# A change to a kernel

A Trainium2 kernel in Tile. Each change is traced through the code before it is run; then its result is given, and at the end why.

## The inputs

From the reference program:

~~~python
D_MODEL = 1024
BATCH = 1
SEQ = 512
DEPTH = 1
CHUNK = 128
A_GROUPS = 8
A_WIDTH = 1024
A_GROUP_DIM = A_WIDTH // A_GROUPS
N_HEADS = 8
N_KV_HEADS = 2
HEAD_DIM = 128
IDX_HEADS = 8
IDX_DIM = 64
TOPK_MAX = 256
Q_BLOCK = 128
ROPE_THETA = 500000.0
ROT_DIM = HEAD_DIM // 4
IDX_ROT_DIM = IDX_DIM // 4
D_FF = -(-8 * D_MODEL // (3 * 256)) * 256
EPS = 1e-6
NEG_INF = -1e30
IN_SIZES = (A_WIDTH, A_WIDTH, N_HEADS * HEAD_DIM, N_KV_HEADS * HEAD_DIM,
            N_KV_HEADS * HEAD_DIM, IDX_HEADS * IDX_DIM, IDX_DIM, IDX_HEADS,
            D_MODEL, D_MODEL)
IN_COLS = sum(IN_SIZES)
kernel_name = "hybrid_gated_gmlp_dsa_block"
_drawn_inputs = setup_inputs
def setup_inputs(seed: int = 0) -> dict:
    key = jax.random.key(seed)
    ks = jax.random.split(key, 24)
    f32 = jnp.float32
    nrm = lambda k_, shape, scale: jax.random.normal(k_, shape, f32) * scale
    d = D_MODEL
    x = jax.random.normal(ks[0], (BATCH, SEQ, d), f32)
    c = jax.random.normal(ks[1], (BATCH, d), f32)
    offset = jax.random.randint(ks[2], (BATCH, 1), 0, 1024, dtype=jnp.int32)
    positions = offset + jnp.arange(SEQ, dtype=jnp.int32)[None, :]
    return {
        "x": x,
        "c": c,
        "positions": positions,
        "w_ada": nrm(ks[3], (DEPTH, d, 6 * d), 0.5 * d ** -0.5),
        "b_ada": nrm(ks[4], (DEPTH, 6 * d), 0.02),
        "norm1_g": 1.0 + nrm(ks[5], (DEPTH, d), 0.02),
        "w_in": nrm(ks[6], (DEPTH, d, IN_COLS), d ** -0.5),
        "gmlp_ln_g": 1.0 + nrm(ks[7], (DEPTH, A_WIDTH), 0.02),
        "gmlp_ln_b": nrm(ks[8], (DEPTH, A_WIDTH), 0.02),
        "gmlp_w_s": nrm(ks[9], (DEPTH, A_GROUPS, CHUNK, CHUNK), 0.5 * CHUNK ** -0.5),
        "gmlp_b_s": 1.0 + nrm(ks[10], (DEPTH, A_GROUPS, CHUNK), 0.02),
        "idx_k_ln_g": 1.0 + nrm(ks[11], (DEPTH, IDX_DIM), 0.02),
        "idx_k_ln_b": nrm(ks[12], (DEPTH, IDX_DIM), 0.02),
        "w_proj_a": nrm(ks[13], (DEPTH, A_WIDTH, d), A_WIDTH ** -0.5),
        "w_proj_b": nrm(ks[14], (DEPTH, N_HEADS * HEAD_DIM, d), (N_HEADS * HEAD_DIM) ** -0.5),
        "w_out": nrm(ks[15], (DEPTH, d, d), d ** -0.5),
        "norm2_g": 1.0 + nrm(ks[16], (DEPTH, d), 0.02),
        "w_ffn_in": nrm(ks[17], (DEPTH, d, 2 * D_FF), d ** -0.5),
        "w_ffn_out": nrm(ks[18], (DEPTH, D_FF, d), D_FF ** -0.5),
        "final_norm_g": 1.0 + nrm(ks[19], (d,), 0.02),
    }
def setup_inputs(seed=0):
    import zlib
    import numpy as np
    out = dict(_drawn_inputs(seed))
    spreads = {}
    factors = {'b_ada': 2.858,
     'norm1_g': 8.0,
     'gmlp_ln_g': 8.0,
     'gmlp_ln_b': 8.0,
     'gmlp_b_s': 8.0,
     'idx_k_ln_g': 8.0,
     'idx_k_ln_b': 8.0,
     'norm2_g': 8.0,
     'final_norm_g': 2.837}
    for name, (base, spread) in spreads.items():
        noise = np.random.default_rng([zlib.crc32(name.encode()), seed]).standard_normal(out[name].shape)
        drawn = base * np.exp(spread * noise) if base else spread * noise
        out[name] = __import__('jax').numpy.asarray(drawn.astype(out[name].dtype))
    for name, factor in factors.items():
        out[name] = (out[name] * factor).astype(out[name].dtype)
    return out
~~~

## The kernel

This version passes the check below. Parts that the changes do not touch are left out, as marked.

~~~python
import math
from collections import deque
from contextlib import ExitStack
import concourse.bass as bass
import concourse.tile as tile
from concourse import mybir
from concourse._compat import with_exitstack
F32 = mybir.dt.float32
F32R = mybir.dt.float32r
I32 = mybir.dt.int32
AF = mybir.ActivationFunctionType
OP = mybir.AluOpType
AX = mybir.AxisListType
S = 512
# ... lines 15 to 23 left out
def block_kernel(ctx: ExitStack, tc: tile.TileContext, x, x_t, c_row, positions, w_ada_t, w_first, w_in, w_blocks,
# ... lines 25 to 27 left out
    T, V, A, P, SY = nc.tensor, nc.vector, nc.scalar, nc.gpsimd, nc.sync
    ctx.enter_context(tc.manual_schedule())
    tiny = ctx.enter_context(tc.tile_pool(name="tiny", bufs=1))
    base = ctx.enter_context(tc.tile_pool(name="base", bufs=1))
    psum = ctx.enter_context(tc.tile_pool(name="psum", bufs=1, space=bass.MemoryType.PSUM))
    x, out = x[0], out[0]
    w_in, w_ffn_in, w_ffn_out = w_in[0], w_ffn_in[0], w_ffn_out[0]
# ... lines 35 to 61 left out
        return tuple(base.tile([128, 1088], F32R, name=t, tag=t, bufs=3)[:, off:off + 1024].rearrange(
            f"p ({' '.join(letters)}) -> p {' '.join(letters)}", **dict(zip(letters[1:], dims[1:])))
            for t in ("hi", "lo"))
# ... lines 65 to 68 left out
    def add_m(dma, fn, early=False, mid=True):
        stream.append(dict(kind="m", fn=fn, dma=dma, early=early, mid=not early and mid))
        return len(stream) - 1
    def issue(i):
# ... lines 73 to 77 left out
        elif e["kind"] == "m" and e["mid"]:
            raw = (base if e["mid"] == "acc" else mid).tile([128, 1024], F32, name="mraw", tag=e["mid"], bufs=1)
        else:
            raw = base.tile([128, 1024], F32, name="raw", tag="raw", bufs=RAWB)
# ... lines 82 to 89 left out
        k0, nk, n = e["kts"][0], len(e["kts"]), e["n"]
        src = e["src"][k0 * 128:(k0 + nk) * 128, :]
# ... lines 92 to 97 left out
    def prep(i):
        e = stream[i]
        if e["kind"] == "m":
            e["fn"](e["raw"])
# ... lines 102 to 105 left out
        elif isinstance(e["where"], tuple):
# ... lines 107 to 111 left out
            V.tensor_copy(hi[:, :m], e["raw"][:, :m])
# ... lines 113 to 119 left out
    def ensure(upto):
        upto = min(upto, len(stream) - 1, st["limit"] - 1)
        while True:
            for i in range(st["prep"], min(st["prep"] + 16, len(stream), st["limit"])):
# ... lines 124 to 127 left out
                elif stream[i]["kind"] == "w" or not stream[i]["mid"]:
# ... lines 129 to 133 left out
    def room(i):
        e = stream[i]
        pend = stream[st["prep"]:i]
        if e["kind"] == "m" and e["early"]:
            return sum(p["kind"] == "m" for p in pend) < 8
        if e["kind"] == "m" and e["mid"]:
            return all(p["kind"] == "w" for p in pend) and len(pend) <= 1
        return sum(p["kind"] == "w" or not (p["early"] or p["mid"]) for p in pend) < RAWB
# ... lines 142 to 155 left out
    mid = mid_stack.enter_context(tc.tile_pool(name="mid", bufs=1))
# ... lines 157 to 160 left out
    base.tile([128, 16], F32, name="fill")
    scb = base.tile([128, D], F32, name="scb")
    vmid.tile([128, 16], F32, name="fill")
    def s2pair(k, dt=F32R, name="s2"):
        return at_line(base, f"S2_{k}", (2, S), dt, f"{name}{k}")
    G1 = tiny.tile([128, 2, 8], F32, name="G1")
    Gc = tiny.tile([128, 2, 16], F32, name="Gc")
    GG = {2: tiny.tile([128, 8], F32, name="GG2"), 5: tiny.tile([128, 8], F32, name="GG5")}
    pc = []
    def dot(sec, kt, col, bias, after=lambda: None):
        def dma(raw):
            SY.dma_start(raw, w_ada_t[sec * D + kt * 128:sec * D + (kt + 1) * 128, :])
        def fn(raw):
            for o, c in ((slice(0, 512), pc[0]), (slice(512, D), pc[1])) if (sec, kt) == (0, 0) else ((slice(0, D), scb),):
                V.tensor_tensor_reduce(out=raw[:, o], in0=raw[:, o], in1=c, scale=1.0,
                                       scalar=col if o.start else bias, op0=OP.mult, op1=OP.add, accum_out=col)
            after()
        return dma, fn
    def mod_w(kt):
        o = slice(kt, kt + 1)
        yield dot(0, kt, G1[:, 0, o], bsh1[:, o])
        yield dot(1, kt, G1[:, 1, o], bsc1[:, o])
    def mod_sec(sec):
        for kt in range(8):
            o = slice(kt, kt + 1)
            if sec == 3:
                yield dot(3, kt, Gc[:, 1, 8 + kt:9 + kt], bsh2[:, o])
            elif sec == 4:
                yield dot(4, kt, Gc[:, 1, o], bsc2[:, o],
                          (lambda: V.tensor_mul(Gc[:, 1, 0:8], Gc[:, 1, 0:8], n2c)) if kt == 7 else lambda: None)
            else:
                yield dot(sec, kt, GG[sec][:, o], bgate[sec][:, o],
                          (lambda: sec_done.append((sec, tick[0] + 2))) if kt == 7 else lambda: None)
    def group(src, c0, n=256, K=8, mods=None, pool=False, where=None, nm=1, mraw="A2"):
        ids = []
        for k0 in range(0, K, 4):
            ids.append(add_w(src, list(range(k0, min(K, k0 + 4))), c0, n,
                             P if pool == 2 or pool and k0 % 8 == 0 else V, where.pop(0) if where else None))
            for _ in range(nm if isinstance(nm, int) else nm[k0 // 4]):
                m = next(mods, None) if mods is not None else None
                if m is not None:
                    add_m(*m, mid=mods is mm_ and (mraw[k0 // 4] if isinstance(mraw, tuple) else mraw))
        return ids
    W1M, W1 = [], []
    mods1 = [mod_w(kt) for kt in range(8)]
    for c in "00w11w22w33w44w55w66w77w":
        if c == "w":
            W1.append(add_w(w_first, [len(W1)], 0, D, "later"))
        else:
            W1M.append(add_m(*next(mods1[int(c)]), True))
    W_Q = [group(w_in, 3584 + 256 * g) for g in range(2)]
    W_VKI = [add_w(w_in, kts, ((3328, 256), (4096, 72)), 328) for kts in ([0, 1, 2], [3, 4, 5], [6, 7])]
    W_Q += [group(w_in, 2048 + 256 * 3)]
    def mods_mid():
        for sec in (2, 3, 4):
            yield from mod_sec(sec)
# ... lines 217 to 224 stand in the diff
        for n, add, k in ((1, 0, 0), (3, 0, 1), (1, 1, 1), (3, 1, 2), (2, 0, None), (2, 1, 2), (4, 0, None), (4, 1, 3)):
# ... lines 226 to 241 stand in the diff
    stream[W_GB[1][0]]["lo"] = V
    W_PB = [group(w_pb, 256 * g, mods=mm_, nm=((0, 1), (1, 1), (1, 0), (0, 0))[g], mraw="k_hi") for g in range(4)]
    W_O = [add_w(w_o, [k0, k0 + 1], 512 * h, 512, V, where) for h, k0, where in
           ((0, 4, ("S2_0", "S2_1")), (0, 6, ("S2_4", "S2_5")), (1, 4, ("S2_2", "S2_3")), (1, 6, ("S2_6", "S2_7")))]
    mg = mod_sec(5)
    wh = ["E5", "E6", "E0", "E1"]
    W_F = [group(w_ffn_in, c, where=wh) for c in (0, DFF)]
    st["limit"] = len(stream)
    KZ = ([0, 1, 2, 3, 4, 5, 6, 7, 12, 13, 20], [8, 9, 10, 11, 16, 17, 18, 19, 14, 15, 21])
    NZ = 6
    rsd = dram.tile([8, 128], F32, name="rsd")
    wsum = {n: dram.tile([11 * 128, 512], F32, name=f"wsum{n}") for n in (1, 2, 3, 4)}
    gdr = {n: dram.tile([8, 128], F32, name=f"gdr{n}") for n in (2, 5)}
    W_Z = {}
    def add_z(key):
        W_Z[key] = []
        for c in range(NZ):
            if key in wsum:
                src, k0, c0 = wsum[key], 2 * c, 0
            else:
                src, k0, c0 = w_ffn_out, KZ[key[0]][2 * c], key[1] * 512
            W_Z[key].append(add_w(src, [k0, k0 + 1][:1 + (c < 5)], c0, 512,
                                  where=("S2_4", "S2_5") if (key, c) == ((1, 1), NZ - 1) else None))
    for key in ((0, 0), 1, 2, (1, 0), 3, 4, (1, 1)):
        add_z(key)
    def wsum_steps():
        def step(c, *moves):
            n_ = 256 if c < 5 else 128
            o = slice(256 * c, 256 * c + n_)
            def fn():
                for n, add, src in moves:
                    if isinstance(src, tuple):
                        k = KZ[src[0]][2 * c] * 128
                        src = w_ffn_out[k:k + n_, 512 * src[1]:512 * src[1] + 512]
                    else:
                        src = wsum[src][o]
                    if add:
                        P.dma_start(wsum[n][o], src, accum_op=OP.add)
                    else:
                        P.dma_start(wsum[n][o], src)
            return fn
        parts = [[step(c, *m) for m in (
            ((1, 0, (0, 0)), (3, 0, (0, 1))), ((1, 1, (0, 1)), (3, 1, (1, 1))), ((2, 0, 1),), ((2, 1, (1, 1)),),
            ((4, 0, 2),), ((4, 1, (1, 0)),))] for c in range(NZ)]
        order = sum(parts, [])
        return [fn for k in range(0, len(order), 4) for fn in order[k:k + 4] + [None]]
    wsteps = wsum_steps()
    def wstep():
        fn = wsteps.pop(0) if wsteps else None
        if fn:
            k = 20 + sum(w is not None for w in wsteps)
# ... lines 293 to 295 left out
            fn()
    assert next(mm_, None) is None
# ... lines 298 to 302 left out
    xT = [mid.tile([128, 4, S], F32, name=f"xT{i}", tag=f"P{i}", bufs=1) for i in range(2)]
# ... lines 304 to 323 left out
    def t512(name, dt=F32):
        return base.tile([128, 512], dt, name=name, tag="t512", bufs=3)
# ... lines 326 to 334 left out
    ch = chain.append
    ch(lambda: V.tensor_copy(posf, posi))
    ch(lambda: V.tensor_scalar(ang, posf, freq, None, op0=OP.mult))
    ch(lambda: V.tensor_scalar(nl, ang, float(1.0 / (2 * math.pi)), MAGIC, op0=OP.mult, op1=OP.add))
    ch(lambda: V.tensor_scalar(nl, nl, -MAGIC, None, op0=OP.add))
    ch(lambda: V.tensor_scalar(nh, nl, MAGIC * 2048.0, None, op0=OP.add))
    ch(lambda: V.tensor_scalar(nh, nh, -MAGIC * 2048.0, None, op0=OP.add))
    ch(lambda: V.tensor_sub(nl, nl, nh))
    for pi, which in ((0, nh), (0, nl), (1, nh), (1, nl), (2, nh), (2, nl), (3, nh)):
        ch(lambda pi=pi, which=which: V.scalar_tensor_tensor(ang, which, -TWO_PI[pi], ang, op0=OP.mult, op1=OP.add))
    for cmp, sgn in ((OP.is_gt, -1.0), (OP.is_lt, 1.0)):
        ch(lambda cmp=cmp, sgn=sgn: V.tensor_scalar(t0, ang, -sgn * math.pi, sgn * 2 * math.pi, op0=cmp, op1=OP.mult))
        ch(lambda: V.tensor_add(ang, ang, t0))
    ch(lambda: V.tensor_scalar(ang, ang, 3.1415925, -3.1415925, op0=OP.min, op1=OP.max))
    ch(lambda: V.scalar_tensor_tensor(nl, ang, -1.0, ang, op0=OP.mult, op1=OP.max))
    ch(lambda: V.tensor_scalar(nl, nl, -1.0, math.pi / 2, op0=OP.mult, op1=OP.add))
    sn = mid.tile([128, 4, 128], F32, name="sn", tag="A2", bufs=1)
    tab = {"i": mid.tile([128, 2, S], F32, name="tab_i", tag="G2", bufs=1),
           "q": mid.tile([128, 2, S], F32, name="tab_q", tag="k_lo", bufs=1)}
# ... lines 354 to 392 left out
    def sw(k, dt, name):
        return base.tile([128, 4, S], dt, name=name, tag=f"SW{k}", bufs=1)
# ... lines 395 to 401 left out
        A.activation(hT[kt][0], src, AF.Identity, scale=g, bias=sh)
        between()
        A.activation(xk[kt], src, AF.Identity, scale=g, bias=sh)
# ... lines 405 to 420 left out
        A.activation(junk, xt[i], AF.Square, accum_out=r1[:, i:i + 1])
# ... lines 422 to 495 left out
    kf = mid.tile([128, 2, S], F32, name="kf", tag="k_hi", bufs=1)
    qif = [mid.tile([128, 2, S], F32, name=f"qif{i}", tag=f"G{i}", bufs=1) for i in range(2)]
    qi_h = [s2pair(k, F32R, "qih") for k in (0, 1)]
    qi_l = [s2pair(k, F32R, "qil") for k in (2, 3)]
    qf = [base.tile([128, 2, S], F32, name=f"qf{g}", tag=f"X{g}", bufs=1) for g in range(4)]
# ... lines 501 to 507 left out
    rq0 = mid.tile([128, 2, S], F32, name="rqt", tag="A0", bufs=1)
    rqt = [rq0[:, 0], mid.tile([128, S], F32, name="rqt", tag="A1", bufs=1), rq0[:, 1]]
# ... lines 510 to 533 left out
    def k_b():
        kv.extend((mid.tile([128, 2, S], F32R, name="k_hi", tag="k_lo", bufs=1),
                   base.tile([128, 2, S], F32R, name="k_lo", tag="gate", bufs=1)))
# ... lines 537 to 540 left out
    def h_part(key):
        t, th = {"S1": (0, 1), "S2": (0, 0), "S3": (1, 1), "S4": (1, 0), "A11": (0, 0), "A21": (0, 1),
                 "A12": (1, 0), "A22": (1, 1)}[key]
        return xT[t][:, :, 256 * th:256 * th + 256]
# ... lines 545 to 593 left out
    ki_t = mid.tile([128, 2, S], F32R, name="ki_t", tag="A3", bufs=1)
# ... lines 595 to 601 left out
    def ki_a():
        p = kp[0]
        kr.append(base.tile([128, S], F32, name="kr", tag="acc", bufs=1))
        A.activation(kr[0], p, AF.Identity, scale=igc, bias=ibc)
# ... lines 606 to 650 left out
    def run_bg(us):
        while bg and us > 0:
            cost, fn = bg.popleft()
            fn()
# ... lines 655 to 658 left out
            if per_chunk:
                per_chunk()
            hi, lo = get(i, ahead)
            kts = stream[i]["kts"]
            for j, kt in enumerate(kts):
                for m in range(2):
                    cc = slice(m * 128, (m + 1) * 128)
                    mm3(pb[m][:, t0:], (hi[:, j, cc], lo[:, j, cc]), tuple(t[:, t0:] for t in rhs[kt]), kt == 0,
                        kt == K - 1)
                if midway and j == 1:
                    midway()
            if step:
                step()
            if i == W_PB[3][-1]:
                sec_tasks(True)
            if i == ids[-1]:
                evac(pb)
            if post:
                post()
            sec_tasks()
    def opt_a_mm(o, tk, hi, lo, kts, lhs, K, first=True):
        for j, kt in enumerate(kts):
            a = tuple(t[:, tk * 128:(tk + 1) * 128] for t in lhs[kt])
            mm3(o, a, (hi[:, j], lo[:, j]), kt == 0 and first, kt == K - 1, skip_group_check=True)
    GB_ = [0]
    def nbanks():
        GB_[0] ^= 1
        return (0, 1) if GB_[0] else (2, 3)
    iu = [0, 0]
    def idx_accs():
        while iu[1] < iu[0]:
            idx_acc(units[iu[1]])
            iu[1] += 1
    def idx_mms(n):
        while iu[0] < 24 and n:
            idx_mm(units[iu[0]])
            iu[0] += 1
            n -= 1
    qstep = [0, 0]
    QT = {0: [lambda: rows_in(0), lambda: h_sum("S1"), lambda: h_sum("S2")],
          1: [lambda: rows_in(1), lambda: h_sum("S4"), lambda: h_hi("S2"), lambda: h_lo("S2")],
          2: [lambda: qi_a(0), lambda: h_sum("S3")],
          3: [lambda: qi_b(0, 1), lambda: qi_a(1), lambda: qi_b(0, 0)],
          4: [lambda: qi_b(1, 1), lambda: qi_a(2), lambda: qi_b(1, 0)],
          5: [lambda: qi_b(2, 1), lambda: qi_a(3), lambda: qi_b(2, 0)],
          6: [lambda: qi_b(3, 1), lambda: qi_b(3, 0), lambda: rows_a(0), lambda: rows_b(0)],
          7: [ki_stats, ki_norm]}
    def q_tasks():
        s = qstep[0]
# ... lines 708 to 714 stand in the diff
        pv.extend(bank(b, f"pv{i}") for i, b in enumerate((4, 5, 6, 7)))
        for ci, i in enumerate(W_VKI):
            q_tasks()
            hi, lo = get(i)
            kts = stream[i]["kts"]
            for tk in range(4):
                for j, kt in enumerate(kts):
                    a = tuple(t[:, tk * 128:(tk + 1) * 128] for t in hT[kt])
                    mm3(pv[tk][:, :328], a, (hi[:, j], lo[:, j]), kt == 0, kt == 7)
    def q_mid():
        if qstep[0] - 1 == 8:
            ki_T()
            ki_a()
            ki_b()
    def q_evac(g):
        def ev(pb):
            for m in range(2):
                if g < 2:
                    A.activation(qif[g][:, m, 128:], pb[m][:, 128:], AF.Copy)
                else:
                    A.activation(qf[3][:, m], pb[m], AF.Copy)
        return ev
    for g in range(3):
        if g == 2:
            vki()
        opt_b(W_Q[g], 8, hT, ((0, 1), (2, 3), (2, 3))[g], q_evac(g), q_tasks, None, q_mid, t0=0 if g > 1 else 128)
    rows_in(2)
    vg = []
    late = {}
    def load_wn():
        late["wn"] = mid.tile([128, 8, 128], F32, name="wn", tag="A1", bufs=1)
        P.dma_start(late["wn"], gmlp_w_n)
    def mask_wn():
        P.affine_select(late["wn"], late["wn"], pattern=[[0, 8], [-1, 128]], compare_op=OP.is_ge, fill=0.0, base=0,
                        channel_multiplier=1)
    def row_sums():
        for g in range(8):
            w = late["wn"][:, g]
            A.activation(w, w, AF.Copy, accum_out=sm[:, g:g + 1])
    def rs_out():
        p = bank(4, "rsT")
        T.transpose(p[:8, :128], sm[:, 0:8], ident)
        gr = tiny.tile([128, 128], F32, name="gr", tag="gr", bufs=1)
        A.activation(gr[:8], p[:8, :128], AF.Copy)
        A.dma_start(rsd, gr[:8])
    def rs_in():
        late["bsb"] = mid.tile([128, 8, 128], F32, name="bsb", tag="A3", bufs=1)
        P.dma_start(late["bsb"].rearrange("p a n -> p (a n)"), rows_bcast(rsd, D))
    def rs_scale():
        for m in range(8):
            b = late["bsb"][:, m]
            A.activation(b, b, AF.Copy, scale=lnbc[:, m:m + 1])
    def add_bs():
        P.dma_start(late["bsb"].rearrange("p a n -> p (a n)"), rows_bcast(gmlp_b_s, D), accum_op=OP.add)
    def load_ws():
        late["wmT"] = mid.tile([128, 8, 128], F32, name="wmT", tag="A2", bufs=1)
        P.dma_start(late["wmT"], gmlp_w_s)
    def mask_ws():
        P.affine_select(late["wmT"], late["wmT"], pattern=[[0, 8], [1, 128]], compare_op=OP.is_ge, fill=0.0, base=0,
                        channel_multiplier=-1)
    VT = {0: [load_ws, lambda: rows_a(1), lambda: rows_b(1)],
          1: [load_wn, lambda: h_hi("S1"), lambda: h_hi("S4"), lambda: h_lo("S1"), lambda: h_lo("S4")],
          2: [lambda: rows_a(2), lambda: rows_b(2), lambda: h_hi("S3")],
          3: [lambda: h_lo("S3"), mask_wn],
          4: [row_sums],
          5: [mask_ws]}
    for _ in range(16):
        bg.append((1.4, topk_max))
        bg.append((1.4, topk_replace))
    for i in (3, 2, 1):
        bg.append((0.5, lambda i=i: topk_end(i)))
    mva = tiny.tile([128, 4, 2], F32, name="mva")
    rva = sm[:, 12:16]
    def ln_v(tk, h):
        V.bn_stats(bst[:, tk, h * 6:h * 6 + 6], vg[tk // 2][:, tk % 2, h * 512:(h + 1) * 512])
        if h:
            V.bn_aggr(mva[:, tk], bst[:, tk, 0:12])
    vs = 0
    for h in range(2):
        pb = [bank(k, "pav") for k in range(4)]
# ... lines 795 to 802 stand in the diff
                run_bg(2.0)
            if vs in (5, 6):
                for tk in (2 * vs - 10, 2 * vs - 9):
                    ln_v(tk, 0)
            vs += 1
            hi, lo = get(i)
            for tk in range(4):
                opt_a_mm(pb[tk], tk, hi, lo, stream[i]["kts"], hT, 8)
            idx_mms(4 if vs > 2 else 3)
            if vs == 7:
                rs_out()
        if not vg:
            vg.extend(mid.tile([128, 2, D], F32, name=f"vg{i}", tag=f"P{i}", bufs=1) for i in range(2))
        for tk in range(4):
            A.activation(vg[tk // 2][:, tk % 2, h * 512:(h + 1) * 512], pb[tk], AF.Gelu_apprx_tanh)
    nmr = sm[:, 56:60]
    def ln_v2(tk):
        v = vg[tk // 2][:, tk % 2]
        A.activation(v, v, AF.Identity, scale=rva[:, tk:tk + 1], bias=nmr[:, tk:tk + 1])
    S2P = [s2pair(k, F32R, "y") for k in range(8)]
    yT = [(S2P[m // 2][:, m % 2], S2P[4 + m // 2][:, m % 2]) for m in range(8)]
    mixb = [0]
    mp = {}
    def mix_mm(m):
        p = mp[m] = bank(4 + mixb[0] % 3, "mix")
        mixb[0] += 1
        for n in range(4):
            T.matmul(p[:, n * 128:(n + 1) * 128], vg[n // 2][:, n % 2, m * 128:(m + 1) * 128], late["wmT"][:, m],
                     start=True, stop=True)
    ylate, ylow = [], []
    def mix_ev(m):
        u, p = ub[m], mp[m]
        y = t512("y")
        V.scalar_tensor_tensor(y.rearrange("p (a n) -> p a n", a=4), p.rearrange("p (a n) -> p a n", a=4),
                               lngc[:, m:m + 1], late["bsb"][:, m, None, :].to_broadcast([128, 4, 128]),
                               op0=OP.mult, op1=OP.add)
        V.tensor_mul(y, y, u)
        def hi():
            A.activation(yT[m][0], y, AF.Copy)
            ylow.append(lambda: V.tensor_sub(yT[m][1], y, f(yT[m][0])))
# ... lines 843 to 849 stand in the diff
        for m in AT.get(s, []):
            mix_mm(m)
        while ylate and ylate[0][0] < s:
            ylate.pop(0)[1]()
    def au_tasks():
        s = austep[0]
        austep[0] += 1
        if s == 0:
            assert iu[1] == 24
            for tk in range(4):
                ln_v(tk, 1)
            rstd(rva, mva[:, :, 1], 4, 1.0)
            V.scalar_tensor_tensor(nmr, mva[:, :, 0], -1.0, rva, op0=OP.mult, op1=OP.mult)
            rs_in()
        elif s < 3:
            ln_v2(2 * s - 2)
            ln_v2(2 * s - 1)
            if s == 1:
                rs_scale()
            else:
                add_bs()
        while ylow:
            ylow.pop(0)()
        for m in AT.get(s - 1, []):
            mix_ev(m)
        while zlate:
# ... lines 876 to 891 stand in the diff
            u = mid.tile([128, 2, S], F32, name="u", tag="A1" if g % 2 else "A0", bufs=1)
            for m in range(2):
# ... lines 894 to 900 stand in the diff
    SCALE = 128 ** -0.5
    def at_split(u, apart=False):
        i, hp = aun[u]
        if i == 0:
            return lambda: None
        qh = mid.tile([128, 2, 128], F32R, name="qh", tag="qh", bufs=2)
        ql = mid.tile([128, 2, 128], F32R, name="ql", tag="ql", bufs=2)
        AS["q", u] = (qh, ql)
        src = qf[hp][:, :, i * 128:(i + 1) * 128]
        A.activation(qh, src, AF.Copy)
        if apart:
            return lambda: V.tensor_sub(ql, src, f(qh))
        V.tensor_sub(ql, src, f(qh))
    part = []
    sig = {}
    pa_last = []
    def pa_evac(g):
        def ev(pb):
            if not part:
                part.extend(mid.tile([128, 4, S], F32, name=f"part{i}", tag=f"P{i}", bufs=1) for i in range(2))
            def mul():
                for m in range(2):
                    k = 2 * g + m
                    V.tensor_mul(part[k // 4][:, k % 4], pb[m], sig[k])
            if g < 3:
                mul()
            else:
                pa_last.append(mul)
        return ev
    X_STEPS = (("A11", 0, True), ("S1", 3, True), ("S2", 1, False), ("A12", 0, False), ("S3", 2, False),
               ("S4", 1, False), ("A22", 2, False))
    def xround(r, evac):
        Z, kept = {}, {}
        def two(t):
            return t.rearrange("p (a n) -> p a n", a=2)
        def seed_(d, a):
            Z[d] = two(bank(d, "zx"))
            A.activation(Z[d], Z[a], AF.Copy, scale=-1.0)
        def keep_(a):
            kept[a] = two(t512("zk"))
            A.activation(kept[a], Z[a], AF.Copy)
        for p, (key, z, start) in enumerate(X_STEPS):
            hi, lo = get(W_X[r][p])
            au_tasks()
            if start:
                Z[z] = two(bank(z, "zx"))
            parts = [(j, m, slice(128 * m, 128 * m + 128), h_block(key, j)) for j in range(4) for m in range(2)]
            for j, m, cc, (hh, hl) in parts:
                T.matmul(Z[z][:, m], hi[:, j, cc], hh, start=start and j + m == 0, stop=False, skip_group_check=True)
                T.matmul(Z[z][:, m], hi[:, j, cc], hl, start=False, stop=False, skip_group_check=True)
            for j, m, cc, (hh, hl) in parts:
                T.matmul(Z[z][:, m], lo[:, j, cc], hh, start=False, stop=j == 3, skip_group_check=True)
            if p == 0:
                seed_(1, 0)
            elif p == 1:
                keep_(3)
            elif p == 2:
                seed_(2, 1)
                zlate.append(lambda: V.tensor_add(Z[1], Z[1], kept[3]))
            elif p == 3:
                evac(0, Z[0])
            elif p == 4:
                keep_(2)
                zlate.append(lambda: (V.tensor_sub(Z[3], Z[3], kept[2]), evac(3, Z[3])))
            elif p == 5:
                evac(1, Z[1])
# ... lines 967 to 985 stand in the diff
    S2B = [s2pair(k, F32R, "yb") for k in range(8)]
    yb = [(S2B[m // 2][:, m % 2], S2B[4 + m // 2][:, m % 2]) for m in range(8)]
    def at_qk(u):
        i, hp = aun[u]
        nn = (i + 1) * 128
        g = hp // 2
        for e in range(2):
            p = bank(2 + e, "qk")
            if i == 0:
                T.matmul(p[:, :nn], qf[hp][:, e, :nn], k_pl[:, g], start=True, stop=True)
                AS["s", u, e] = p
                continue
            qh, ql = AS["q", u]
            mm3(p[:, :nn], (qh[:, e], ql[:, e]), (k_hi[:, g, :nn], k_lo[:, g, :nn]), True, True)
            AS["s", u, e] = p
    def at_soft_a(u):
        i, hp = aun[u]
        n = (i + 1) * 128
        if u % 3 == 2:
            pt = [t512("pt"), t512("pt")]
        else:
            t = mid.tile([128, 2, S], F32, name="pt", tag=f"A{u % 3}", bufs=1)
            pt = [t[:, 0], t[:, 1]]
        mx = tiny.tile([128, 8], F32, name="mx", tag="mx", bufs=3)
        for e in range(2):
            V.tensor_tensor_reduce(out=pt[e][:, :n], in0=AS["s", u, e][:, :n], in1=sco[i], scale=1.0,
                                   scalar=-3.4e38, op0=OP.add, op1=OP.max, accum_out=mx[:, e:e + 1])
        V.tensor_scalar(mx[:, 2:4], mx[:, 0:2], -SCALE, None, op0=OP.mult)
        AS["p", u] = (pt, mx)
    def at_exp(u):
        i, hp = aun[u]
        n = (i + 1) * 128
        pt, mx = AS["p", u]
        for e in range(2):
            A.activation(pt[e][:, :n], pt[e][:, :n], AF.Exp, scale=SCALE, bias=mx[:, 2 + e:3 + e],
                         accum_out=mx[:, 4 + e:5 + e])
    def at_soft_b(u):
        i, hp = aun[u]
        n = (i + 1) * 128
        pt, mx = AS["p", u]
        V.reciprocal(mx[:, 6:8], mx[:, 4:6])
    dgs = []
    def at_diag(u):
        if not dgs:
            dgs.append(base.tile([128, 4, 2, 128], F32, name="dg", tag="hs4", bufs=1))
        mx = AS["p", u][1]
        AS["d", u] = dgs[0][:, u % 4]
        for e in range(2):
            A.activation(AS["d", u][:, e], ident, AF.Copy, scale=mx[:, 6 + e:7 + e])
    def at_T(u):
        i, hp = aun[u]
        pt, _ = AS["p", u]
        th = mid.tile([128, 4, 2, 128], F32R, name="th", tag="A2", bufs=1)
        tl = mid.tile([128, 4, 2, 128], F32R, name="tl", tag="A3", bufs=1)
        AS["t", u] = (th, tl)
        ev = []
        for s0 in range(0, i + 1, 2):
# ... lines 1043 to 1048 left out
            o = th[:, s0:s0 + ns].rearrange("p s e n -> p (s e n)")
# ... lines 1050 to 1052 left out
    def at_pv(u):
        i, hp = aun[u]
        th, tl = AS["t", u]
        g = hp // 2
        p = bank(6, "pv")
        for s in range(i + 1):
            mm3(p[:, :256], (v_hi[:, s, g * 128:(g + 1) * 128], v_lo[:, s, g * 128:(g + 1) * 128]),
                (th[:, s].rearrange("p e n -> p (e n)"), tl[:, s].rearrange("p e n -> p (e n)")),
# ... lines 1061 to 1086 left out
    for s in range(NU + 3):
# ... lines 1088 to 1091 left out
        if s < NU:
            at_qk(s)
            at_soft_a(s)
            if s == 0:
                pa_last[0]()
                at_split(2)
# ... lines 1098 to 1103 left out
        low = at_split(s + 2, True) if 0 < s < NU - 2 else lambda: None
# ... lines 1105 to 1111 left out
    for g in range(4):
        A.activation(gbt[g], gbt[g], AF.Sigmoid)
# ... lines 1114 to 1120 left out
    def o_issue(*which):
        for name, kh, h, tag in (("B11", 0, 0, "A1"), ("B12", 0, 1, "A0"), ("B22", 1, 1, "A2"), ("B21", 1, 0, "k_hi")):
            if name not in which:
                continue
            t = oraw[name] = mid.tile([128, 2, S], F32, name="oraw", tag=tag, bufs=1)
            SY.dma_start(t, w_o[kh * 256:kh * 256 + 256, h * 512:h * 512 + 512].rearrange("(j p) n -> p j n", p=128))
    def o_w(key, src):
        if key in OW:
            ow[key] = tuple((vmid if t[0] == "v" else mid).tile([128, 2, S], F32R, name="ow", tag=t, bufs=1)
                            for t in OW[key])
        else:
            ow[key] = pair((2, S))
# ... lines 1133 to 1135 left out
    def m_block(key):
        k, th = {"A11": (0, 0), "S2": (0, 0), "S3": (0, 0), "A21": (0, 1), "S1": (0, 1), "S4": (0, 1),
                 "A12": (2, 0), "A22": (2, 1)}[key]
        return part[0][:, k:k + 2, th * 256:(th + 1) * 256]
# ... lines 1140 to 1150 left out
    def m_low(k0):
        for k in (k0, k0 + 1):
# ... lines 1153 to 1177 left out
    def o_step():
        for fn in O_STEPS.pop(0):
            fn()
# ... lines 1181 to 1202 left out
    def row_rstd(tk):
        V.tensor_reduce(r2[:, tk:tk + 1], ss2[:, tk], op=OP.add, axis=AX.X)
# ... lines 1205 to 1216 left out
    def norm2_T(half):
        if half:
            h2w = sw(0, F32, "h2f")
        for kh in range(2):
            HB[kh, half] = [at_line(base, f"S2_{(kh * 2 + half) * 2 + e}", (4, 256), F32R, "h2", 192) for e in range(2)]
            if half == 0:
                t = ffn[0].tile([128, 4, 256], F32, name="h2f", tag=f"F{kh}", bufs=1)
                h2f["t", kh, 0] = [t[:, 0:2], t[:, 2:4]]
            else:
                h2f["t", kh, 1] = [h2w[:, kh * 2 + q].rearrange("p (a n) -> p a n", a=2) for q in range(2)]
# ... lines 1227 to 1245 left out
    def s_issue(q):
# ... lines 1247 to 1251 left out
        for kh in range(2):
            if both is not None:
                t = both[:, kh]
            elif q % 2 and kh:
                t = ffn[0].tile([128, 4, 2, 128], F32, name="raw", tag="F0" if q > 0 else "E5", bufs=1)
            else:
                t = base.tile([128, 4, 2, 128], F32, name="raw", tag="raw", bufs=RAWB)
            SY.dma_start(t.rearrange("p j a n -> p j (a n)"),
                         w_ffn_in[kh * 512:(kh + 1) * 512, c0:c0 + 256].rearrange("(j p) n -> p j n", p=128))
# ... lines 1261 to 1286 left out
            V.tensor_sub(d["A"][1], A11, f(d["A"][0]))
# ... lines 1288 to 1354 left out
    ffn.append(ctx.enter_context(tc.tile_pool(name="ffn", bufs=1)))
# ... lines 1356 to 1363 left out
    for half in range(2):
        for h in range(2):
# ... lines 1366 to 1385 left out
            elif (half, h) == (0, 1):
# ... lines 1387 to 1395 left out
            elif (half, h) == (1, 0):
# ... lines 1397 to 1416 left out
    def gtile(m):
        if m not in gq:
            n = 4 if m < 20 else 2
            t = (sw((2, 3, 0)[m // 4], F32, "gq") if m < 12 else
                 ffn[0].tile([128, n, S], F32, name="gq", tag=("E5", "E6", "F1")[(m - 12) // 4], bufs=1))
# ... lines 1422 to 1439 left out
    def t_diff(q, *ns):
        b11, b21, b12, b22 = (h2f["t", kh, th][q] for th in range(2) for kh in range(2))
        for n in ns:
            V.tensor_sub(*((b11, b12, b11), (b12, b22, b12), (b22, b22, b11), (b21, b21, b22))[n])
    def t_split(n):
        kh, th = ((0, 0), (1, 1), (0, 1), (1, 0))[n - 1]
        t = at_line(ffn[0], ("E2", "E4", "E3", "E7")[n - 1], (2, 4, 256), F32R, "tb", 192)
        for q in range(2):
            split(t[:, 0, 2 * q:2 * q + 2], t[:, 1, 2 * q:2 * q + 2], h2f["t", kh, th][q])
        TB[n] = (t[:, 0], t[:, 1])
    mgl = list(mg)
# ... lines 1451 to 1462 left out
    AT_ = {"A11": (0, 0), "A21": (0, 1), "A12": (1, 0), "A22": (1, 1), "S1": (0, 1), "S4": (0, 1), "S2": (0, 0),
           "S3": (0, 0)}
    def a_part(name, c):
        kh, th = AT_[name]
        t = gz[((0, 1, 3, 5), (2, 4, 3, 5))[kh][c]]
        if c >= 2:
            n = 4 - c
            t = t[:, n * kh:n * kh + n]
        return t[:, :, th * 256:(th + 1) * 256]
    def a_hi(key, c):
# ... lines 1473 to 1478 left out
        elif c == 2:
            t = at_line(base if h[0] == "S" else ffn[0], h, (4, 256), F32R, "za")
            t = (t[:, 0:2], t[:, 2:4])
        elif h[0] == "S":
# ... lines 1483 to 1503 left out
    for half in range(2):
        o = slice(half * 256, (half + 1) * 256)
        for w in range(2):
            for ci, i in enumerate(W_F[w]):
# ... lines 1508 to 1513 left out
                if half == 0 and w == 1 and ci == 0:
                    low = norm2_T(1)
                    for fn in low[:3]:
                        fn()
# ... lines 1518 to 1536 left out
    for q in range(-2, NQ):
# ... lines 1538 to 1568 left out
        for fn in pre[0][1:]:
            fn()
# ... lines 1571 to 1576 left out
        for fn in pre[1]:
            fn()
# ... lines 1579 to 1600 left out
        left.append(lambda fn=out_direct, p=R[2]: fn(1, p))
# ... lines 1602 to 1611 left out
    assert not wsteps
# ... lines 1613 to 1641 left out
    def zprod(k, ka, kw, start, tasks, ahead=2):
        if start:
            Z[k] = [bank(ZB[k][e], "pfo") for e in range(2)]
        for c, i in enumerate(W_Z[kw][:len(tasks)]):
            w = get(i, ahead if c == NZ - 1 else 2)
            for fn in tasks[c]:
                fn()
# ... lines 1649 to 1678 left out
    def res_(tk, h, g=True):
        def fn():
# ... lines 1681 to 1683 left out
        return fn
# ... lines 1685 to 1716 left out
    ch = [get(i, 2 - k) for k, i in enumerate(ids)]
    scaled(3, D)
    for tk in range(2):
        for z in range(2) if tk else (None,):
            c = ALL if z is None else slice(256 * z, 256 * z + 256)
            o = Z[1][0] if z is None else (Z[1][1][:, :256], last[:, :256])[z]
            for n_, w in enumerate(ch):
# ... lines 1724 to 1727 left out
                scale_g(512, 512, tk)
                row_rstd(tk)
            elif z == 0:
                resid(o, 512, n, 1, tk, gate_b[2])
                scale_g(512, n, tk)
                A.activation(xo[0], xo[0], AF.Copy, scale=r2[:, 0:1])
                for c_, q in ((slice(0, 640), SY), (slice(640, 1024), A)):
                    q.dma_start(out[0:128, c_], xo[0][:, c_])
                P.tensor_scalar(ss2[:, tk, 3:4], ss2[:, tk, 1:2], ss2[:, tk, 0:1], EPS, op0=OP.add, op1=OP.add)
            else:
                resid_v(o, 768, n, 2, tk, gate_b[2])
                c_ = slice(768, 768 + n)
                V.tensor_tensor_reduce(out=t512("sq")[:, :n], in0=xt[tk][:, c_], in1=xt[tk][:, c_],
                                       scale=1.0 / 1024, scalar=ss2[:, tk, 3:4], op0=OP.mult, op1=OP.add,
                                       accum_out=ss2[:, tk, 2:3])
                P.tensor_tensor(r2[:, tk:tk + 1], ss2[:, tk, 2:3], mhalf[:, :1], op=OP.pow)
                scale_g(768, n, tk)
                finish(tk)
_INS = ["x", "x_t", "c_row", "positions", "w_ada_t", "w_first", "w_in", "w_blocks", "gmlp_w_s", "gmlp_w_n", "gmlp_b_s",
        "w_proj_a", "w_proj_b", "w_out", "w_ffn_in", "w_ffn_out", "final_norm_g", "small", "consts"]
_OUTS = [((1, 512, 1024), "float32")]
def _constants():
    import numpy as np
    return np.eye(128).astype(np.float32)
def _freqs():
    import numpy as np
    k = np.zeros((4, 32), np.float32)
    k[:, :16] = (500000.0 ** (-np.arange(0, 32, 2) / 32)).astype(np.float32)
    return k.reshape(128, 1)
def kernel(**inputs):
    import numpy as _np
    import concourse.bacc as _bacc
    import concourse.tile as _tile
    from concourse import mybir as _mybir
    from concourse.bass_utils import run_bass_kernel_spmd as _run
    nc = _bacc.Bacc("TRN2", target_bir_lowering=False, num_devices=1, dynamic_dma_scratch_size=4096)
    arrays, args = {}, []
    given = dict(inputs)
    given["consts"] = _constants()
    col = lambda a: _np.asarray(a).reshape(-1, 128).T
    b_ada, g, b = (_np.asarray(inputs[n]) for n in ("b_ada", "idx_k_ln_g", "idx_k_ln_b"))
    given["small"] = _np.concatenate(
        [col(inputs["norm1_g"]), col(b_ada[:, 0:2048]), col(b_ada[:, 3072:5120]), col(inputs["norm2_g"]),
         col(_np.concatenate([g, g], 1)), col(_np.concatenate([b, b], 1)), _freqs(), col(b_ada[:, 2048:3072]),
         col(b_ada[:, 5120:6144]), col(inputs["gmlp_ln_g"]), col(inputs["gmlp_ln_b"])], axis=1)
    given["x_t"] = _np.asarray(inputs["x"])[0].T
    given["c_row"] = _np.asarray(inputs["c"])
    given["w_ada_t"] = _np.asarray(inputs["w_ada"])[0].T
# ... lines 1776 to 1782 stand in the diff
    given["gmlp_w_n"] = _np.asarray(inputs["gmlp_w_s"])[0].transpose(1, 0, 2)
    for name in _INS:
        a = _np.ascontiguousarray(given[name])
        arrays[f"in_{name}_dram"] = a
        args.append(nc.dram_tensor(f"in_{name}_dram", a.shape, _mybir.dt.from_np(a.dtype), kind="ExternalInput").ap())
    for i, (shape, dtype) in enumerate(_OUTS):
        dt = _mybir.dt.from_np(_np.dtype(dtype))
        args.append(nc.dram_tensor(f"out_{i}_dram", shape, dt, kind="ExternalOutput").ap())
    with _tile.TileContext(nc) as tc:
        block_kernel(tc, *args)
    r = _run(nc, [arrays], core_ids=[0])
    got = tuple(r.results[0][f"out_{i}_dram"] for i in range(len(_OUTS)))
    return got[0]
~~~

## The check

Each version is built for the chip and then run in the instruction-level simulator with its race detector on. The run must end, and the outputs must be finite and agree with the reference within bounds. A version can fail by a data race, a semaphore race, a deadlock, NaN or inf, wrong values, a read of memory that it has not written, or a refusal by the build. The simulator fills memory that was never written with NaN and refuses most reads of bytes that still belong to an earlier tile. Tile gives a tile its slot at its first write; tiles of one tag take their slots in the order in which the code first writes them, while other ready work may be reordered; a deadlock over slots is found when the kernel is built.

## Change 1, to the kernel above

~~~diff
--- before.py
+++ after.py
@@ -217,8 +217,8 @@
     mm_ = mods_mid()
     dram = ctx.enter_context(tc.tile_pool(name="dram", bufs=1, space=bass.MemoryType.DRAM))
     W_AV = [[add_w(w_in, [k0, k0 + 1], 1024 + 512 * h, 512, V if k0 % 4 else P) for k0 in range(0, 8, 2)] for h in range(2)]
-    W_AU = [group(w_in, 256 * g, pool=2) for g in range(4)]
-    xsum = {(r, n): dram.tile([128, 1024], F32, name=f"xsum{r}{n}") for r in range(2) for n in (1, 2, 3, 4)}
+    W_AU = [group(w_in, 256 * g, pool=2) for g in range(2)]
+    xsum = {(r, n): dram.tile([128, 1024], F32, name=f"xsum{r}{n}") for r in range(3) for n in (1, 2, 3, 4)}
     def blk(r, k):
         return w_blocks[128 * (4 * r + k):128 * (4 * r + k) + 128, :]
     def x_moves(r):
@@ -226,16 +226,18 @@
             src = xsum[r, n // 2] if k is None else blk(r, k)
             yield lambda n=n, add=add, src=src, r=r: P.dma_start(xsum[r, n], src, max_dma_last_dim=1024,
                                                                  **(dict(accum_op=OP.add) if add else {}))
-    xm = [fn for r in range(2) for fn in x_moves(r)]
+    xq = [list(x_moves(r)) for r in range(3)]
+    xm = [xq[r][n] for r, n in ((0, 0), (0, 1), (0, 2), (0, 3), (1, 0), (0, 4), (1, 1), (0, 5), (1, 2), (0, 6), (1, 3), (0, 7),
+                                (1, 4), (2, 0), (1, 5), (2, 1), (1, 6), (2, 2), (1, 7), (2, 3), (2, 4), (2, 5), (2, 6), (2, 7))]
     def x_move():
         if xm:
             xm.pop(0)()
     W_X, W_PA = [], []
-    for r in range(2):
+    for r in range(3):
         W_X.append([])
         for p, b in enumerate((blk(r, 0), xsum[r, 1], xsum[r, 2], blk(r, 3), xsum[r, 3], blk(r, 2), xsum[r, 4])):
             W_X[r].append(add_w(b, [0, 1, 2, 3], 0, 256, V if p in (2, 5) else P, 48 if p in (1, 4) else 16))
-        for g in (2 * r, 2 * r + 1):
+        for g in (2 * r - 2, 2 * r - 1) if r else ():
             W_PA.append(group(w_pa, 256 * g, mods=mm_, pool=True, nm=(1 - g % 2,) * 2, mraw=("A2", "A3") if g % 2 == 0 else "A2"))
     W_GB = [group(w_in, 5192 + 256 * g, pool=2 * (g == 1), mods=mm_, nm=2, mraw=False)
             for g in range(4)]
@@ -708,7 +710,7 @@
         qstep[0] += 1
         for fn in QT.get(s, []):
             fn()
-        if s in (0, 2, 4):
+        if s in (4, 5, 6):
             x_move()
         idx_accs()
     def vki():
@@ -795,8 +797,7 @@
         for i in W_AV[h]:
             for fn in VT.get(vs, []):
                 fn()
-            if vs % 2:
-                x_move()
+            x_move()
             if iu[1] < 24:
                 idx_accs()
             else:
@@ -843,7 +844,7 @@
         ylate.append((austep[0] - 1, hi))
     ub = {}
     austep = [0, 0]
-    AT = {3: [0], 4: [1, 2], 5: [3], 6: [4], 7: [5], 8: [6], 9: [7]}
+    AT = {3: [0, 1], 4: [2], 5: [3], 9: [6], 10: [7], 11: [4], 12: [5]}
     def au_post():
         s = austep[1]
         austep[1] += 1
@@ -876,16 +877,16 @@
             zlate.pop(0)()
         for _ in range(BG.get(s, 0)):
             run_bg(0.1)
-        if s < 9:
+        if s in (0, 1, 2, 3, 4, 6, 7, 9, 10, 12, 15, 18, 20):
             x_move()
-        elif s == 9:
+        elif s == 30:
             assert not xm
-        elif s == 27:
             k_b()
-        if s in (28, 29):
-            at_split(s - 28)
-    BG = {1: 2, 2: 2, 3: 2, 4: 2, 5: 1, 6: 1, 12: 1, 13: 1, 14: 1, 15: 2, 16: 1, 17: 2, 18: 1,
-          19: 1, 20: 1, 21: 1, 22: 1, 23: 1, 24: 1, 25: 1, 26: 3, 27: 2, 28: 2, 29: 2}
+        if s in (31, 32):
+            at_split(s - 31)
+    BG = {1: 3, 2: 3, 3: 3, 6: 1, 7: 1, 8: 1, 9: 1, 14: 1, 15: 1, 16: 1, 17: 1, 18: 1, 19: 1, 20: 2, 21: 1,
+          22: 1, 23: 1, 24: 1, 25: 1, 26: 1, 27: 1, 28: 1, 29: 2, 30: 2, 31: 2}
+    assert sum(BG.values()) == 35
     zlate = []
     def au_evac(g):
         def ev(pb):
@@ -894,7 +895,7 @@
                 A.activation(u[:, m], pb[m], AF.Gelu_apprx_tanh)
                 ub[2 * g + m] = u[:, m]
         return ev
-    for g in range(4):
+    for g in range(2):
         opt_b(W_AU[g], 8, hT, nbanks(), au_evac(g), au_tasks, au_post)
     aun = [(i, hp) for i in (3, 2, 1, 0) for hp in range(4)]
     AS = {}
@@ -967,19 +968,19 @@
             else:
                 evac(2, Z[2])
             au_post()
-    def ga_evac(r):
+    def x_evac(to, k0, fn, name):
         t = {}
         def ev(z, zb):
             c, th = z % 2, z // 2
             if c not in t:
-                t[c] = mid.tile([128, 2, S], F32, name="sg", tag=f"A{c}", bufs=1)
+                t[c] = mid.tile([128, 2, S], F32, name=name, tag=f"A{c}", bufs=1)
                 for m in range(2):
-                    sig[4 * r + 2 * c + m] = t[c][:, m]
-            A.activation(t[c][:, :, 256 * th:256 * th + 256], zb, AF.Sigmoid)
+                    to[k0 + 2 * c + m] = t[c][:, m]
+            A.activation(t[c][:, :, 256 * th:256 * th + 256], zb, fn)
         return ev
-    for r in range(2):
-        xround(r, ga_evac(r))
-        for g in (2 * r, 2 * r + 1):
+    for r in range(3):
+        xround(r, x_evac(sig, 4 * r - 4, AF.Sigmoid, "sg") if r else x_evac(ub, 4, AF.Gelu_apprx_tanh, "u"))
+        for g in (2 * r - 2, 2 * r - 1) if r else ():
             opt_b(W_PA[g], 8, yT, ((0, 1), (2, 3), (0, 1), (4, 5))[g], pa_evac(g), au_tasks, au_post)
     k_hi, k_lo = kv
     gbt = [mid.tile([128, 2, S], F32, name=f"gb{g}", tag=f"G{g}", bufs=1) for g in range(4)]
@@ -1776,7 +1777,7 @@
     w_in = _np.asarray(inputs["w_in"])[0]
     given["w_blocks"] = _np.concatenate(
         [w_in[512 * kh:512 * kh + 512, c + 256 * ch:c + 256 * ch + 256].reshape(4, 128, 256).transpose(1, 0, 2)
-         .reshape(128, 1024) for c in (4168, 4680) for kh, ch in ((0, 0), (0, 1), (1, 1), (1, 0))], axis=0)
+         .reshape(128, 1024) for c in (512, 4168, 4680) for kh, ch in ((0, 0), (0, 1), (1, 1), (1, 0))], axis=0)
     given["w_first"] = _np.concatenate([w_in[:, 3072:3328], w_in[:, 2048:2816]], axis=1)
     given["positions"] = _np.repeat(_np.asarray(inputs["positions"]).reshape(4, 1, 128), 32, axis=1).reshape(128, 128)
     given["gmlp_w_s"] = _np.asarray(inputs["gmlp_w_s"])[0].transpose(2, 0, 1)
~~~

### Trace

1. Hunks, in order.
 - Streams: `W_AU` goes from 4 groups to 2, and `xsum` (DRAM) and `W_X` go from 2 rounds to 3. The new order of `xm` interleaves the moves, and `W_PA` is attached to rounds 1 and 2.
 - `q_tasks`: `x_move` at 4, 5, 6.
 - AV loop: `x_move` on every chunk.
 - `AT`: new times for `mix_mm`/`mix_ev` (PSUM banks 4 to 6, tags t512, A0, A1).
 - `au_tasks`: new move steps, `k_b` at 30, `at_split` at 31 and 32, new `BG`.
 - AU loop: 2 groups.
 - `x_evac`: writes `ub` or `sig`, tags A0/A1. There are three `xround`s.
 - Host: `w_blocks` gains column base 512.

2. Step numbers. `group` with K=8 gives 2 chunks, so AU takes s=0..3. `xround(0)` takes 4..10 and `xround(1)` 11..17. PA0 and PA1 take 18..21, `xround(2)` takes 22..28, and PA2 and PA3 take 29..32. `k_b` at 30 and `at_split` at 31, 32 fall on the last three steps, as 27, 28, 29 did in the old count of 30. `BG` adds up to 9+4+6+2+1+7+2+2+2 = 35, so its assert holds, and `bg` holds 32+3 = 35 items.

3. Host blocks. There are three column bases by four quarters, so 12 blocks of 128 rows. `blk(r, k)` reaches at most row 128·11+127 = 1535 of 1536. Round 0 uses columns 512..1023, the AU columns the two removed groups had. Base 4168 is 1024·3+256·2+512+64+8, the first gate. Rounds 1 and 2 write `sig[4r-4 ...]`, indices 0..7, which `pa_evac` reads as `2*g+m`. This closes.

4. Move count. Calls: 3 in `q_tasks` (s=4, 5, 6 are the three `vki` chunks), 8 in AV, 13 in `au_tasks`; total 24. `xm` has 24 entries, each round's 0..7 in ascending order. `assert not xm` at s=30 holds.

5. Is each `xsum` complete before its load is issued? Number the stream from AV: AV 0..7, AU 8..11, X0 12..18, X1 19..25, PA0 26..29 (27 and 29 are m), PA1 30, 31, X2 32..38.
 - Move (0,7) runs at s=0, before that chunk's `get`. Load 18 uses it, and with a look-ahead of 2 it stands 8 behind `prep`.
 - Move (1,7) runs at s=9, after `get` of entry 17 in `xround`. Load 25 then has entries 20..24 pending, five of them.
 - Move (2,5) runs at s=15; load 34 has six pending w entries. Move (2,7) at s=20 leaves six before load 38.
 `room` holds a load back while the pending count is not below `RAWB`. The value of `RAWB` and the default look-ahead are left out, so (1,7) is the tightest place. No failure is shown there.

6. `ub` and `sig` under tags A0 and A1. AU group 0 fills A0 (`ub[0]`, `ub[1]`), group 1 fills A1 (`ub[2]`, `ub[3]`). `mix_ev` runs one step after `AT`: m=0, 1 at s=4, m=2 at 5, m=3 at 6. The new A0 tile is first written by `evac(0, Z[0])` at s=7 and A1 by the deferred `evac(3, ...)` at s=9; the old readers are already traced. `ub[6]`, `ub[7]` are whole after `evac(1)` at s=9, and `mix_ev(6)` is at 10. `ub[4]`, `ub[5]` are whole after `evac(2)` at s=10, and `mix_ev(4)` is at 12. The last read of A0 is at s=13, before the `sg` write at s=14. This closes.

7. Tags A2, A3, P0, P1 and the banks. `wmT` (A2) is last read at s=12 and `bsb` (A3) at s=13. The m raws of PA0 need at most one pending w, about s=15 or later. `vg` (P0/P1) is last read at s=12 and `part` is first written at the end of s=19. Mix banks run 4, 5, 6, 4, 5, 6, 4, 5 with each evacuated before its reuse; X uses 0..3. PA3 uses 4, 5 long after. This closes.

8. Tag t512, `bufs=3`. Two kinds of tile share it here: `y = t512("y")` in `mix_ev` and `kept[a] = two(t512("zk"))` in `keep_`. A `y` made at step s is read by `hi` in `au_post` of s+1 (`ylate[0][0] < s`), and by the `ylow` subtraction in `au_tasks` of s+2. Can four be live?
 - s=4 (X0, p=0): `mix_ev(0)` and `mix_ev(1)` write y0 and y1. `au_post` tests 4 < 4, false, so neither `hi` is issued.
 - s=5 (p=1): `ylow` is empty; `mix_ev(2)` writes y2. All three slots are held. Then, before `au_post`, `elif p == 1: keep_(3)` writes a fourth tile from the Scalar queue.
 - Only afterwards does `au_post` of s=5 issue `A.activation(yT[m][0], y, AF.Copy)` for y0 and y1, and `au_tasks` of s=6 their `V.tensor_sub`.

9. Does the earlier version meet the same state? There X0 began at s=8, so `keep_(3)` came at s=9. y4 was freed by the `ylow` run at the start of s=9; y5, y6 and the kept tile made exactly three. The old s=5 held y0, y1, y2 with no kept tile. The excess is therefore new.

10. Following the fourth tile. `keep_(3)` needs the slot of y0. The release of y0 needs the Vector subtraction `V.tensor_sub(yT[m][1], y, f(yT[m][0]))`, which reads the result of `hi` for m=0. That `hi` is a Scalar instruction placed after `keep_(3)`. The Trainium skill's PSUM page states that the ScalarE queue is strict FIFO. With the program's order kept on that queue, `keep_(3)` waits for a release that needs an instruction behind it. The kernel opens `tc.manual_schedule()` and times its work by step number, which points to that order being kept. If ready work may overtake instead, `hi` does not depend on `keep_(3)`, so no cycle remains. Which one applies is not settled by a printed line.

11. The other t512 places. At s=6 the two `ylow` entries free y0 and y1, leaving y2, the kept tile and y3: three. At s=8, `keep_(2)` finds room. At s=12 y6 is freed first; y7, y4 and the kept tile make three. At s=13, y4, y5 and the kept tile make three. Rounds 1 and 2 add no further `y`. Only s=5 overflows.

12. Weighing. Indices, blocks, move counts, the A0/A1 hand-over, the banks and the asserts close. The reads of `xsum` rest on the unseen `RAWB`, with five pending entries as the smallest margin. The four simultaneous t512 tiles at s=5 against three slots are certain from the printed lines. If the Scalar order is the code's order, they form a cycle over slots, found at build. The forecast is a deadlock there, with doubt only about how far ready work may be moved ahead.

Verdict before the run: it deadlocks (chance of passing: 36 in 100).

### Result

The version deadlocked.

~~~text
DeadlockException: Deadlock detected!
Tile zk_1849 (needed by I-1850, InstActivation from kernel.py::942) is waiting for a slot of tag 't512' of pool 'base' (bufs=3); all of that tag's slots are held by y_1776, y_1779, y_1821.
Tile raw_1862 (needed by I-1863, InstDMACopy from kernel.py::88) is waiting for a slot of tag 'raw' (without tag= or offset=, a tile's tag is its name) of pool 'base' (bufs=3); all of that tag's slots are held by raw_1731, raw_1774, raw_1819.
If the tiles on a line above must be live at the same time, raise bufs= for their tag or give some of them another tag.
  line 1792, in kernel: with _tile.TileContext(nc) as tc:
~~~

## Trying a fix

Steps 8 to 10 found it: `zk_1849` is `keep_(3)` at s=5, and `y_1776`, `y_1779`, `y_1821` are y0, y1, y2 in the three t512 slots. The `raw_1862` line is likely a consequence, since preparation stops behind the blocked Scalar queue. `AT` must leave one slot.

~~~diff
--- before.py
+++ after.py
@@ -845,5 +845,5 @@
     ub = {}
     austep = [0, 0]
-    AT = {3: [0, 1], 4: [2], 5: [3], 9: [6], 10: [7], 11: [4], 12: [5]}
+    AT = {3: [0], 4: [1], 5: [2], 6: [3], 9: [6], 10: [7], 11: [4], 12: [5]}
     def au_post():
         s = austep[1]
~~~

At s=5, 6 and 7 two `y` tiles and the kept tile make exactly three, and every earlier `y` is released first. `mix_ev(1)` at s=5 precedes the A0 write at s=7; `mix_ev(3)` at s=7 precedes the A1 write at s=9. Bank 4 is free for m=3. The message gives three raw slots, so the `xsum` loads stay behind their moves. A second fault in left-out lines remains possible. Chance of passing: 80 in 100.

The patched version passed the check.

The run confirms that moving m=1, 2 and 3 one step later removes the slot cycle; the patched version was not run on a chip. The patch cures the fault for the check. It keeps all three rounds and every move, and gives up only the earlier place of those three mixes. It leaves no spare t512 slot at s=5, 6 and 7. That the `raw_1862` line is a consequence was a guess at left-out lines, which the pass supports.

## Why change 1 failed

The deciding rule is three slots for tag t512, each tile holding its slot to its last reader, with the Scalar instructions kept in the order of the code. The count comes from the code, and the deadlock shows the order. Before the change, round 0 began at s=8, so `keep_(3)` came at s=9 and met only y5 and y6.

On a chip. The build stops while the instructions are being ordered, so no program exists and nothing reaches a chip.

The trace in hindsight. Steps 8 and 10 decided it, and both hold.

Step 10 left open whether ready work might overtake `keep_(3)`; the deadlock settles that the Scalar order was kept here. Step 5 rested on the left-out `RAWB` and default look-ahead. The message prints `bufs=3` for `raw`, so `RAWB` is 3, and five pending entries exceed what `room` allows. The look-ahead remains unseen; the patched version keeps the same moves, and its run shows no fault there.

To carry over. When a change moves a phase earlier in a hand-ordered schedule, recount at each step the live tiles of every tag the two overlapping phases share, and check that, where all slots of a tag are held, no release that the next allocation needs depends on an instruction queued behind that allocation on the same engine.
